# A change to a kernel

A Trainium2 kernel in raw Bass. Each change is traced through the code before it is run; then its result is given, and at the end why.

## The inputs

From the reference program:

~~~python
D_MODEL = 1024
BATCH = 1
SEQ = 1024
DEPTH = 2
GRID_W = 64
CTX_LEN = 256
N_MIXERS = 4
N_A = (DEPTH + 3) // N_MIXERS
N_B = (DEPTH + 2) // N_MIXERS
N_C = (DEPTH + 1) // N_MIXERS
N_D = DEPTH // N_MIXERS
EPS = 1e-6
ROPE_THETA = 10000.0
Q_BLOCK = 128
D_RNN = 1280
RG_BLOCKS = 8
RG_BW = D_RNN // RG_BLOCKS
RG_CONV = 4
RG_CONV_LEFT = 2
RG_C = 8.0
NA_HEADS = 16
NA_DH = D_MODEL // NA_HEADS
NA_KR = 8
NA_KC = 16
GQA_HEADS = 16
GQA_KV = 4
GQA_GROUP = GQA_HEADS // GQA_KV
GQA_DH = D_MODEL // GQA_HEADS
DIFF_HEADS = 8
DIFF_DH = D_MODEL // (2 * DIFF_HEADS)
D_FF = 2816
FFN_CONV = 3
kernel_name = 'hybrid_interleaved_diffusion_trunk'
_drawn_inputs = setup_inputs
def setup_inputs(seed: int = 0) -> dict:
    key = jax.random.key(seed)
    ks = iter(jax.random.split(key, 40))
    f32 = jnp.float32
    D = D_MODEL
    def nrm(shape, scale):
        return jax.random.normal(next(ks), shape, f32) * scale
    def gain(shape):
        return 1.0 + nrm(shape, 0.05)
    u = jax.random.uniform(next(ks), (N_A, 2, D_RNN), f32, 0.9, 0.999)
    return {
        'x': nrm((BATCH, SEQ, D), 1.0),
        'c': nrm((BATCH, D), 1.0),
        'ctx': nrm((BATCH, CTX_LEN, D), 1.0),
        'c_ctx': nrm((D,), 1.0),
        'mod_w': nrm((DEPTH, D, 6 * D), 0.5 * D ** -0.5),
        'mod_b': nrm((DEPTH, 6 * D), 0.02),
        'norm1_g': gain((DEPTH, D)),
        'norm2_g': gain((DEPTH, D)),
        'rg_w_in': nrm((N_A, D, 2 * D_RNN), D ** -0.5),
        'rg_conv_w': nrm((N_A, RG_CONV, D_RNN), RG_CONV ** -0.5),
        'rg_conv_b': nrm((N_A, D_RNN), 0.02),
        'rg_wa': nrm((N_A, 2, RG_BLOCKS, RG_BW, RG_BW), RG_BW ** -0.5),
        'rg_ba': nrm((N_A, 2, D_RNN), 0.02),
        'rg_wx': nrm((N_A, 2, RG_BLOCKS, RG_BW, RG_BW), RG_BW ** -0.5),
        'rg_bx': nrm((N_A, 2, D_RNN), 0.02),
        'rg_lam': jnp.log(u) - jnp.log1p(-u),
        'rg_w_out': nrm((N_A, D_RNN, D), D_RNN ** -0.5),
        'na_w_in': nrm((N_B, D, 3 * D), D ** -0.5),
        'na_rpb': nrm((N_B, NA_HEADS, 2 * NA_KR - 1, 2 * NA_KC - 1), 0.1),
        'na_w_out': nrm((N_B, D, D), D ** -0.5),
        'gqa_w_in': nrm((N_C, D, (GQA_HEADS + 2 * GQA_KV) * GQA_DH), D ** -0.5),
        'gqa_q_norm': gain((N_C, GQA_DH)),
        'gqa_k_norm': gain((N_C, GQA_DH)),
        'gqa_w_out': nrm((N_C, GQA_HEADS * GQA_DH, D), (GQA_HEADS * GQA_DH) ** -0.5),
        'diff_w_in': nrm((N_D, D, 3 * D), D ** -0.5),
        'diff_lq1': nrm((N_D, DIFF_DH), 0.1),
        'diff_lk1': nrm((N_D, DIFF_DH), 0.1),
        'diff_lq2': nrm((N_D, DIFF_DH), 0.1),
        'diff_lk2': nrm((N_D, DIFF_DH), 0.1),
        'diff_subln_g': gain((N_D, 2 * DIFF_DH)),
        'diff_w_out': nrm((N_D, D, D), D ** -0.5),
        'ffn_w_up': nrm((DEPTH, D, 2 * D_FF), D ** -0.5),
        'ffn_conv_w': nrm((DEPTH, FFN_CONV, 2 * D_FF), FFN_CONV ** -0.5),
        'ffn_conv_b': nrm((DEPTH, 2 * D_FF), 0.02),
        'ffn_w_down': nrm((DEPTH, D_FF, D), D_FF ** -0.5),
        'final_g': gain((D,)),
    }
def setup_inputs(seed=0):
    import zlib
    import numpy as np
    out = dict(_drawn_inputs(seed))
    spreads = {}
    factors = {'norm2_g': 2.751,
     'rg_conv_b': 2.989,
     'rg_ba': 31.759,
     'rg_bx': 8.0,
     'na_rpb': 41.196,
     'ffn_conv_b': 7.325}
    for name, (base, spread) in spreads.items():
        noise = np.random.default_rng([zlib.crc32(name.encode()), seed]).standard_normal(out[name].shape)
        drawn = base * np.exp(spread * noise) if base else spread * noise
        out[name] = jnp.asarray(drawn.astype(out[name].dtype))
    for name, factor in factors.items():
        out[name] = (out[name] * factor).astype(out[name].dtype)
    return out
~~~

## The kernel

This version passes the check below. Parts that the changes do not touch are left out, as marked.

~~~python
from contextlib import ExitStack
import concourse.bass as bass
from concourse import mybir
F32 = mybir.dt.float32
F32R = mybir.dt.float32r
ALU = mybir.AluOpType
ACT = mybir.ActivationFunctionType
AX_X = mybir.AxisListType.X
ds = bass.ds
P = 128
D = 1024
SEQ = 1024
CTX = 256
# ... lines 14 to 23 left out
DH = 64
# ... lines 25 to 27 left out
QC = 16
NCB = GW // QC
KC = 32
KC_AT = [min(max(QC * b - NA_KC // 2, 0), GW - KC) for b in range(NCB)]
QR = P // QC
NCH = 5
EPS = 1e-6
MASKED = -1.0e30
BANK = 512
# ... lines 37 to 65 left out
    def __init__(self, eng, sem, base=0):
        self.eng, self.sem, self.base, self.n = eng, sem, base, 0
# ... lines 68 to 74 left out
    def put(self, name, shape, dt=F32):
        n = 4
        for s in shape[1:]:
            n *= s
        t = self.nc.alloc_sbuf_tensor_at(name, shape, dt, offset=self.at)
        self.at += (n + 31) // 32 * 32
        return t
    def same_place(self):
        return Plan(self.nc, self.at)
def build(nc, t, out):
# ... lines 85 to 89 left out
    def sem(name):
        phase_sems.append(nc.alloc_semaphore(name))
        return phase_sems[-1]
# ... lines 93 to 97 left out
    m.sem = sem
# ... lines 99 to 104 left out
    m.ident = pl.put("ident", [P, P])
# ... lines 106 to 123 left out
    m.oT = [Plan(nc, ring_at + (2 + FIRST_PLACE[0]) % 3 * D * 4).put("oT0", [P, SEQ])]
    span = 3 * D * 4
    far = span - KR * P * 4
    m.oraw = [Plan(nc, ring_at + far * i).put(f"oraw{i}", [P, KR, P]) for i in range(2)]
    m.oH = [Plan(nc, ring_at + span + far * i).put(f"oH{i}", [P, KR, P], F32R) for i in range(2)]
    m.oL = [Plan(nc, ring_at + 2 * span + far * i).put(f"oL{i}", [P, KR, P], F32R) for i in range(2)]
    z_at = pl.at
    m.zH = pl.put("zH", [P, KD, TOK], F32R)
    m.zLraw = Plan(nc, pl.at).put("zLraw", [P, KD, TOK])
    m.zL = pl.put("zL", [P, KD, TOK], F32R)
    zp = Plan(nc, z_at)
    m.xraw = zp.put("xraw", [P, TOK // P, D])
    m.vraw = Plan(nc, ring_at + 2 * D * 4).put("vraw", [P, VT, P])
    m.masked = Plan(nc, ring_at + span + 2 * D * 4).put("masked", [P, (2 * NA_KR - 1) * KC])
    zp = Plan(nc, z_at)
    m.outT = zp.put("outT", [P, SEQ // P, D])
    arena = pl.at
    a = Plan(nc, arena)
    m.res = a.put("res", [P, KD, TOK])
    w = a.same_place()
    wp = a.same_place()
    m.rstd1 = wp.put("rstd1", [P, TOK])
    wp = [wp, wp, wp, Plan(nc, ring_at + span), Plan(nc, ring_at + 2 * span)]
    m.modring = [p.put(f"modring{i}", [P, MODG]) for i, p in enumerate(wp)]
    m.sq = w.put("sq", [P, 2, TOK])
    m.ztmp_p = Plan(nc, a.at).put("ztmp_p", [P, 2, BANK])
    tp = Plan(nc, a.at)
    m.sq_t = tp.put("sq_t", [P, 3, BANK])
    m.ztmp_t = tp.put("ztmp_t", [P, 2, BANK])
    w = a.same_place()
    m.G = w.put("G", [P, TOK])
    m.V = w.put("V", [P, TOK])
    m.hH = w.put("hH", [P, 2, TOK], F32R)
    m.hL = w.put("hL", [P, 2, TOK], F32R)
    m.acc = w.put("acc", [P, TOK])
    m.diag_p = w.put("diag_p", [P, BANK // P, P])
    w = Plan(nc, arena)
    m.qH, m.qL, m.kH, m.kL = [], [], [], []
    for i in range(2):
        if i == 1:
            m.vstage = w.same_place().put("vstage", [P, 8, BANK])
        m.qH.append(w.put(f"qH{i}", [P, SEQ], F32R))
        m.qL.append(w.put(f"qL{i}", [P, SEQ], F32R))
# ... lines 167 to 173 stand in the diff
    w = Plan(nc, arena)
    m.xH = w.put("xH", [P, TOK], F32R)
    m.x = Plan(nc, w.at).put("x", [P, TOK])
    m.xL = w.put("xL", [P, TOK], F32R)
    m.xrH = w.put("xrH", [P, TOK], F32R)
    m.xr = Plan(nc, w.at).put("xr", [P, TOK])
    m.xrL = w.put("xrL", [P, TOK], F32R)
    m.A2 = Plan(nc, w.at).put("A2", [P, TOK])
    m.xS = w.put("xS", [P, TOK], F32R)
    m.GG = w.put("GG", [P, TOK])
    m.A = w.put("A", [P, TOK])
    m.RT = [None, None, None, w.put("RT3", [P, TOK])]
    m.RT[0] = w.put("RT0", [P, TOK])
    m.RT[1] = w.put("RT1", [P, TOK])
    t_at = w.at
    m.T = w.put("T", [P, 4, TOK])
    m.RT[2] = w.put("RT2", [P, TOK])
    m.GG2 = Plan(nc, arena).put("GG2", [P, TOK])
    m.A3 = m.x
    wp = Plan(nc, arena + 2 * TOK * 4)
    m.o1H = wp.put("o1H", [P, KR, P], F32R)
    m.o1L = wp.put("o1L", [P, KR, P], F32R)
    m.o1raw = Plan(nc, modring_at).put("o1raw", [P, KR, P])
    wp = Plan(nc, t_at)
    m.yH9, m.yL8, m.yL9, m.yH8 = [wp.put(n, [P, TOK], F32R) for n in ("yH9", "yL8", "yL9", "yH8")]
    w.at = max(w.at, arena + (KD + 2) * TOK * 4 + 4 * 13 * P * 4)
    m.modrow = w.put("modrow", [P, BANK])
    sm = Plan(nc, nc.sbuf_usable_end // 32 * 32 - 64)
    m.rowstat = sm.put("rowstat", [P, 2, 8])
    m.ps = es.enter_context(nc.psum_tensor("ps", [P, 8 * BANK], F32))
    with es:
        run(setup)
        run(front)
        run(back)
def front(nc, m):
    norm2, norm1 = Pieces(nc, m, "n01", 0, 1, TOK, m.ztmp_p), Pieces(nc, m, "n10", 1, 0, TOK, m.ztmp_t)
    att = attention(nc, m, norm1)
    up = ffn(nc, m, 0, TOK, norm2, norm1, att)
    pr = rg_out(nc, m, norm2, up)
    rg = rglru(nc, m, pr)
# ... lines 214 to 249 left out
def mod_turn(nc, m):
    for b in range(4):
        last = nc.tensor.transpose(m.ps[:, MISC + b * P:MISC + (b + 1) * P], m.modrow[:, b * P:(b + 1) * P], m.ident[:, :])
# ... lines 253 to 269 left out
def setup(nc, m):
    t, sem, ps = m.t, m.sem, m.ps
    NT = TOK // P
    x_in = [sem(f"su_x_in{i}") for i in range(NT)]
# ... lines 274 to 298 left out
    def channels(name, a):
        out = []
        for k in range(a.shape[0]):
            for h in range(2):
# ... lines 303 to 309 left out
                out.append((m.vraw[at % P:at % P + 1, at // P, :].rearrange("a (b c) -> a b c", c=RB), half[:, P:RG_BW].unsqueeze(0)))
# ... lines 311 to 318 left out
    with nc.Block() as block:
        @block.sync
        def _(sp):
            for dst, a in first_dmas:
                sp.dma_start(dst, a).then_inc(first_in, 16)
            for i in range(NT):
# ... lines 325 to 337 left out
        def _(gp):
            mo = Order(gp, const)
            mo(nc.gpsimd.memset(m.ident[:, :], 0.0))
            mo(nc.gpsimd.affine_select(out=m.ident[:, :], in_=m.ident[:, :], compare_op=ALU.not_equal, fill=1.0, base=0,
# ... lines 342 to 358 left out
        def _(pe):
# ... lines 360 to 365 left out
            nc.tensor.transpose(ps[:, MISC:MISC + P], m.vraw[:, 0, :], m.ident[:, :]).then_inc(vec_T, 1)
            for i in range(NT):
# ... lines 368 to 370 left out
                for f in range(KD):
                    ins = nc.tensor.transpose(ps[:, x_bank(i) + f * P:x_bank(i) + f * P + P], m.xraw[:, i, f * P:(f + 1) * P], m.ident[:, :])
# ... lines 373 to 386 left out
            for i in range(1, VT):
                n = min(P, N_VEC - i * P)
                ins = nc.tensor.transpose(ps[:, VEC_BANK + (i - 1) * P:VEC_BANK + (i - 1) * P + n], m.vraw[0:n, i, :], m.ident[0:n, 0:n])
# ... lines 390 to 394 left out
        def _(act):
# ... lines 396 to 398 left out
            nc.scalar.activation(m.vec[:, 0:P], ps[:, MISC:MISC + P], ACT.Copy).then_inc(vec_ready, 1)
# ... lines 400 to 402 left out
            for i in range(NT):
                act.wait_ge(x_in[i], 16)
                nc.scalar.activation(m.zLraw[:, :, :].rearrange("p k n -> p (k n)")[:, i * D:(i + 1) * D], m.xraw[:, i, :], ACT.Square, accum_out=m.root[:, i:i + 1]).then_inc(summed, 1)
            act.wait_ge(summed, NT)
            act.wait_ge(const, 4)
            nc.scalar.activation(m.root[:, :], m.root[:, :], ACT.Sqrt, bias=m.eps[:, :], scale=1.0 / D).then_inc(rooted, 1)
# ... lines 409 to 411 left out
            ao(nc.scalar.activation(m.lru[:, 0, :], m.lru[:, 0, :], ACT.Exp, scale=-1.0))
# ... lines 413 to 415 left out
            nc.scalar.activation(m.lru[:, 3, :], m.lru[:, 2, :], ACT.Tanh, scale=0.5).then_inc(act_ln, 1)
            for i, (c, n) in enumerate(chunks(TOK)):
                act.wait_ge(spread, i + 1)
                nc.scalar.activation(m.rstd1[:, c:c + n], ps[:, RSTD_BANK + c:RSTD_BANK + c + n], ACT.Copy).then_inc(rstd_ready, 1)
            act.wait_ge(w_in_raw, 16 * HALF)
            act.wait_ge(mod_used, KD - 3)
            for n in range(2):
                nc.scalar.activation(m.wH[:, n, :], m.wraw[:, n, :], ACT.Copy).then_inc(w_high, 1)
            act.wait_ge(vec_T, 2)
            nc.scalar.activation(m.vec[:, P:N_VEC], ps[:, VEC_BANK:VEC_BANK + N_VEC - P], ACT.Copy).then_inc(vec_ready, 1)
        @block.vector
        def _(dve):
# ... lines 428 to 432 left out
            for i in range(NT):
                copy(i)
            dve.wait_ge(rooted, 1)
            nc.vector.reciprocal(m.root[:, :], m.root[:, :]).then_inc(inverted, 1)
            dve.wait_ge(inverted, 1)
            nc.vector.tensor_tensor(m.diag[:, :, :], m.ident[:, :].unsqueeze(1).to_broadcast([P, NT, P]),
                                    m.root[:, :].unsqueeze(2).to_broadcast([P, NT, P]), ALU.mult).then_inc(diagonal, 1)
# ... lines 440 to 442 left out
            dve.wait_ge(res_ready, NT)
# ... lines 444 to 460 left out
def lru_constants(nc, m, dve, vo, a_order, lru_ready, act_ln):
# ... lines 462 to 465 left out
    vo(nc.vector.reciprocal(r[4], r[4]))
    vo(nc.vector.scalar_tensor_tensor(out=r[3], in0=r[3], scalar=2.0, in1=r[4], op0=ALU.mult, op1=ALU.mult))
    vo(nc.vector.tensor_tensor(r[3], r[3], r[0], ALU.subtract))
    vo(nc.vector.reciprocal(r[1], r[1]))
# ... lines 470 to 477 left out
class Pieces:
    BANKS = (7, 6, 5)
    def __init__(self, nc, m, tag, l, which, ntok, ztmp):
# ... lines 481 to 485 left out
        self.scaled, self.high, self.low = [m.sem(f"{tag}_{n}") for n in ("scaled", "high", "low")]
# ... lines 487 to 496 left out
    def sums(self, pe, c, sq, squares, adds):
# ... lines 498 to 506 left out
    def root(self, act, c):
# ... lines 508 to 510 left out
        self.nc.scalar.activation(self.m.root[:, at // P:(at + n) // P], self.m.ps[:, b:b + n // P], ACT.Sqrt,
                                  bias=self.m.eps[:, :], scale=1.0 / D).then_inc(self.rooted, 1)
    def inverse(self, dve, c):
# ... lines 514 to 517 left out
        nc.vector.reciprocal(root, root).then_inc(self.inverted, 1)
# ... lines 519 to 521 left out
        nc.vector.tensor_tensor(m.diag_p[:, 0:n // P, :], m.ident[:, :].unsqueeze(1).to_broadcast([P, n // P, P]),
                                root.unsqueeze(2).to_broadcast([P, n // P, P]), ALU.mult).then_inc(self.diagonal, 1)
# ... lines 524 to 532 left out
    def place(self, q):
        c, k = divmod(q, KD)
        at, n = self.pieces[c]
        return c, k, at, n, 0 if at < SEQ else 1
    def z_high(self, act, q):
        m = self.m
        c, k, at, n, s = self.place(q)
        act.wait_ge(self.scaled, q + 1)
        self.nc.scalar.activation(m.zH[:, k, at:at + n], self.ztmp[:, q % 2, 0:n], ACT.Identity,
                                  bias=m.mod[:, self.l, s, self.shift + k:self.shift + k + 1]).then_inc(self.high, 1)
    def z(self, dve, q):
        nc, m = self.nc, self.m
        if q < self.n * KD:
# ... lines 546 to 549 left out
            nc.vector.scalar_tensor_tensor(out=self.ztmp[:, q % 2, 0:n], in0=m.res[:, k, at:at + n], scalar=m.gain[:, self.l, self.which, s, k:k + 1],
                                           in1=self.rstd(c), op0=ALU.mult, op1=ALU.mult).then_inc(self.scaled, 1)
# ... lines 552 to 578 left out
def rglru(nc, m, nxt):
    t, sem, ps = m.t, m.sem, m.ps
# ... lines 581 to 603 left out
    for h in range(2):
        for b in range(NB):
# ... lines 606 to 608 left out
            elif h == 0:
# ... lines 610 to 614 left out
    for kind, h, j in units:
        if kind in "xg":
            blocks.append((kind, h, j))
        elif kind == GATES[0]:
# ... lines 619 to 678 left out
    def gpsimd(gp):
# ... lines 680 to 685 left out
        def stack(h, b):
# ... lines 687 to 689 left out
            elif h > 0:
# ... lines 691 to 693 left out
        def whole(h, b):
# ... lines 695 to 697 left out
            elif tile(h, b) > 0:
# ... lines 699 to 704 left out
        def bias_rows(n):
            for q in range(8 * n, 8 * n + 8):
                first = min(max(q - NA_KC // 2, 0), GW - NA_KC)
                at = first - KC_AT[q // QC]
# ... lines 709 to 796 left out
    def place(q):
        c, k = divmod(q, KD)
# ... lines 799 to 804 left out
    def z_mid(act, q):
        z, gain, shift = z_terms(q)
        nc.scalar.activation(z, z, ACT.Identity, scale=gain, bias=shift).then_inc(z_mid_act, 1)
# ... lines 808 to 815 left out
    def z_high_part(act, q):
# ... lines 817 to 826 left out
        nc.scalar.activation(m.zH[:, k, at:at + n], z, ACT.Copy).then_inc(z_high, 1)
# ... lines 828 to 836 left out
    def scalar(act):
        def split(n):
# ... lines 839 to 844 left out
            if kind in "xg":
                nc.scalar.activation(m.wH[:, n % 3, :], m.wraw[:, n % 3, :], ACT.Copy).then_inc(w_high, 1)
            else:
                rows = P if kind == "main" else 3 * RB
                nc.scalar.activation(m.wH[0:rows, n % 3, 0:4 * RG_BW], m.wraw[0:rows, n % 3, 0:4 * RG_BW], ACT.Copy).then_inc(w_high, 1)
        def conv(h, j):
# ... lines 851 to 853 left out
            elif tile(h, j) > 0 and j < REM:
# ... lines 855 to 858 left out
            nc.scalar.activation(xbuf(j), src_of(("x", h, j)), ACT.Identity, scale=vcol(m, "rg_conv_w", 2 * KR + i),
                                 bias=vcol(m, "rg_conv_b", i)).then_inc(x_mid, 1)
            split(B[("x", h, j)] + 3)
        def high(h, j):
            act.wait_ge(x_conv, xn(h, j) + 1)
            nc.scalar.activation(xhigh(j), xbuf(j), ACT.Copy).then_inc(x_high, 1)
# ... lines 865 to 874 left out
        def gates(h, b):
            prior = (h, b - 1) if b > 0 else (h - 1, NB - 1)
            for n, kind in enumerate(GATES):
# ... lines 878 to 883 left out
                nc.scalar.activation(m.T[:, i, :], src_of((kind, h, b)), ACT.Tanh, scale=0.5,
# ... lines 885 to 887 left out
        def rest(h, b):
# ... lines 889 to 894 left out
            for i, kind in enumerate(KINDS):
                nc.scalar.activation(m.RT[i][rows, :], src[RB * i:RB * i + RB, :], ACT.Tanh, scale=0.5,
# ... lines 897 to 903 left out
        def decays(h, b, d):
# ... lines 905 to 915 left out
            nc.scalar.activation(a, tr, ACT.Exp, scale=lrucol(m, 2, i), bias=lrucol(m, 2, i)).then_inc(a_ready, 1)
        def squares(h, b, d):
# ... lines 918 to 921 left out
            nc.scalar.activation(tr, tr, ACT.Tanh, scale=lrucol(m, 0, i), bias=lrucol(m, 0, i)).then_inc(t2_ready, 1)
# ... lines 923 to 927 left out
        def last_high(j):
            act.wait_ge(y_product, 1 if j < REM else 2)
            act.wait_ge(scans, chain_at(1, NB - 1, 1) + 1 if j < REM else chain_at(1, REM, 0) + 1)
            nc.scalar.activation(m.yH8[:, :] if j < REM else m.yH9[:, :], gate_out(1, j), ACT.Copy).then_inc(y_high, 1)
# ... lines 932 to 946 left out
        for h in range(2):
            for b in range(NB):
# ... lines 949 to 951 left out
                rest(h, b)
# ... lines 953 to 962 left out
                elif h == 0:
# ... lines 964 to 994 left out
    def vector(dve):
        to = Order(dve, taps_order)
        do = Order(dve, dir_order)
        def split(n):
# ... lines 999 to 1005 left out
            elif kind == "main":
# ... lines 1007 to 1085 left out
        for h in range(2):
            for b in range(NB):
# ... lines 1088 to 1103 left out
                elif h == 0:
# ... lines 1105 to 1122 left out
                else:
                    nxt.w_low(dve, 1)
                    nxt.w_low(dve, 0)
# ... lines 1126 to 1130 left out
                    nxt.w_low(dve, 2)
# ... lines 1132 to 1163 left out
def rg_out(nc, m, norm, nxt):
    sem, ps = m.sem, m.ps
# ... lines 1166 to 1236 left out
    def w_high_of(act, mt):
# ... lines 1238 to 1241 left out
        elif mt == 1:
            act.wait_ge(rg.unit_done, rg.last_units[0] + 1)
            act.wait_ge(rg.whole_x, KR)
        elif mt == 2:
# ... lines 1246 to 1248 left out
        nc.scalar.activation(oH(mt), oraw(mt), ACT.Copy).then_inc(w_high, 1)
# ... lines 1250 to 1252 left out
    def high(act, k):
        act.wait_ge(y_in[k], 16)
        nc.scalar.activation(yH(k), m.zLraw[:, k, :], ACT.Copy).then_inc(y_high, 1)
# ... lines 1256 to 1296 left out
    def tensor(pe):
# ... lines 1298 to 1337 left out
        for c, (at, n) in enumerate(norm.pieces):
            for k in range(K):
                if c == 1 and k == 4:
                    norm.sums(pe, 0, last_sq(0), LAST + 1, LAST + 1)
                if c == 2 and k == 7:
                    norm.sums(pe, 1, last_sq(1), LAST + 2, LAST + 1)
# ... lines 1344 to 1386 left out
    part.w_high, part.w_low, part.high, part.low = w_high_of, w_low_of, high, low
    part.sync, part.scalar, part.gpsimd, part.tensor, part.vector = sync, scalar, gpsimd, tensor, vector
    return part
def project(nc, m, l, w, K, ntok, norm, nxt):
    sem, ps = m.sem, m.ps
# ... lines 1392 to 1428 left out
    def scalar(act):
        def high(mt):
# ... lines 1431 to 1433 left out
            nc.scalar.activation(m.oH[mt % 2][:, 0:K, :], m.oraw[mt % 2][:, 0:K, :], ACT.Copy).then_inc(w_high, 1)
# ... lines 1435 to 1445 left out
        for k in range(K):
# ... lines 1447 to 1449 left out
            nc.scalar.activation(yH(k)[:, 0:ntok], yraw(k), ACT.Copy).then_inc(y_high, 1)
# ... lines 1451 to 1471 left out
    def tensor(pe):
# ... lines 1473 to 1493 left out
        for c, (at, n) in enumerate(norm.pieces):
            for k in range(K):
                if c == 1 and k == 4:
                    norm.sums(pe, 0, last_sq(0), LAST + 1, LAST + 1)
                if c == 2 and k == 7:
                    norm.sums(pe, 1, last_sq(1), LAST + 2, LAST + 1)
# ... lines 1500 to 1503 left out
    def vector(dve):
        def w_low(mt):
            s = mt % 2
            dve.wait_ge(w_high, mt + 1)
            nc.vector.tensor_tensor(m.oL[s][:, 0:K, :], m.oraw[s][:, 0:K, :], m.oH[s][:, 0:K, :].bitcast(F32), ALU.subtract).then_inc(w_ready, 1)
# ... lines 1509 to 1526 left out
        w_low(0)
        for k in range(K):
            if k == 4:
                w_low(1)
            dve.wait_ge(y_high, k + 1)
            nc.vector.tensor_tensor(yL(k)[:, 0:ntok], yraw(k), yH(k)[:, 0:ntok].bitcast(F32), ALU.subtract).then_inc(y_ready, 1)
        for mt in range(KD - 2):
            add(mt)
            w_low(mt + 2)
# ... lines 1536 to 1551 left out
def ffn(nc, m, l, ntok, norm, tail, nxt):
    t, sem, ps = m.t, m.sem, m.ps
# ... lines 1554 to 1568 left out
    NG = KF // 2
# ... lines 1570 to 1573 left out
    BLOCKS = 6 * NG - 2
# ... lines 1575 to 1595 left out
        before = 2 if s == 0 else 1
# ... lines 1597 to 1602 left out
    def sync(sp):
# ... lines 1604 to 1617 left out
        for j in range(2):
            load("d", NG, j, slot(False, j), BLOCKS + j)
# ... lines 1620 to 1631 left out
    def tensor(pe):
# ... lines 1633 to 1637 left out
        def first_pair():
            for c, (at, n) in enumerate(norm.pieces):
                for u in range(2):
# ... lines 1641 to 1645 left out
                    for k in range(KD):
                        if (c, u) == (0, 0) and norm.n == 3:
                            if k == 1:
                                norm.spread(pe, 1)
                            if k == 5:
                                norm.sums(pe, 2, m.sq[:, (KD - 1) % 2, norm.pieces[2][0]:], KD + 2, KD)
                        if (c, u) == (0, 0) and norm.n == 2:
                            if k == 4:
                                norm.sums(pe, 1, m.sq[:, (KD - 1) % 2, norm.pieces[1][0]:], KD + 1, KD)
# ... lines 1655 to 1738 left out
        pe.wait_ge(w_ready, BLOCKS + 2)
        for c in range(tail.n):
            pe.wait_ge(h_ready, KF + c)
            for mt in range(KD):
                if (c, mt) == (1, LATE):
                    tail.sums(pe, 0, tail_sq(0, KD - 1), KD, KD)
                if KD * c + mt == KD + LATE + 3:
                    tail.spread(pe, 0)
                if (c, mt) == (2, 5):
                    tail.sums(pe, 1, tail_sq(1, KD - 1), 2 * KD, 2 * KD - 1)
                item(c, mt)
    def early_scalar(act):
        act.wait_ge(raw_in[0], 16)
        act.wait_ge(part.prev.unit_done, KD - 1)
        nc.scalar.activation(m.wH[:, place(0), :], m.wraw[:, place(0), :], ACT.Copy).then_inc(w_high, 1)
    def scalar(act):
        def split(first, i, u0, k, n=1):
            for k in range(k, k + n):
# ... lines 1757 to 1762 left out
                nc.scalar.activation(m.wH[:, place(s), :], m.wraw[:, place(s), :], ACT.Copy).then_inc(w_high, 1)
# ... lines 1764 to 1772 left out
        def group(part_, i, b0, u0, first):
# ... lines 1774 to 1776 left out
            for kind, j in part_:
                if kind != "d":
# ... lines 1779 to 1786 left out
                    nc.scalar.activation(dst[:, 0:ntok], src, ACT.Identity, scale=fcol(m, l, 1, col), bias=fcol(m, l, 3, col)).then_inc(mid, 1)
# ... lines 1788 to 1791 left out
                    else:
                        act.wait_ge(h_full, 2 * i + j + 1)
                        nc.scalar.activation(m.hH[:, j, 0:ntok], m.V[:, 0:ntok], ACT.Copy).then_inc(h_high, 1)
# ... lines 1795 to 1801 left out
        def last_unit(src, done, col):
            def high(n, at, end):
                act.wait_ge(h_full, KF + n)
                nc.scalar.activation(m.hH[:, 1, at:end], m.V[:, at:end], ACT.Copy).then_inc(h_high, 1)
            full = 0
            for c, (at, n) in enumerate(banks):
# ... lines 1808 to 1811 left out
                nc.scalar.activation(m.V[:, at:at + n], src[:, at:at + n], ACT.Identity, scale=fcol(m, l, 1, col), bias=fcol(m, l, 3, col)).then_inc(mid, 1)
# ... lines 1813 to 1990 left out
        for mt in range(KD):
            add(0, mt)
        for mt in range(4):
            add(1, mt)
        if tail.n == 3:
            nxt.early_vector(dve)
            add(1, 4)
            add(1, 5)
            tail.inverse(dve, 0)
            add(1, 6)
            add(1, 7)
            for mt in range(4):
                tail.z(dve, mt)
                add(2, mt)
            tail.z(dve, 4)
            for mt in range(4, KD):
                add(2, mt)
            tail.inverse(dve, 1)
        else:
            add(1, 4)
            tail.inverse(dve, 0)
            add(1, 5)
            add(1, 6)
            nxt.early_vector(dve, 0)
            add(1, 7)
            nxt.early_vector(dve, 1)
    part.mod_used = mod_used
    part.early_scalar, part.early_vector = early_scalar, early_vector
    part.sync, part.scalar, part.gpsimd, part.tensor, part.vector = sync, scalar, gpsimd, tensor, vector
    return part
def fcol(m, l, row, col):
    at = VEC_AT["ffn_conv_b"] + l * 2 * KF if row == 3 else VEC_AT["ffn_conv_w"] + (l * 3 + row) * 2 * KF
    return m.vec[:, ds(col + at, 1)]
def attention(nc, m, norm):
    t, sem, ps = m.t, m.sem, m.ps
    def place(i):
        return (i + FIRST_PLACE[0]) % 3
    raw_in = [sem("na_raw_in0"), sem("na_raw_in1")]
    w_high, w_ready = sem("na_w_high"), sem("na_w_ready")
    spilled, constants = sem("na_spilled"), sem("na_constants")
# ... lines 2031 to 2037 stand in the diff
    NT = NP * NR
    w_in = t["na_w_in"][0].rearrange("(k p) n -> p k n", p=P)
    part = Bag()
    SCALE = DH ** -0.5
    KEY_ROW = [0, 4]
    KEY_ROWS = [11, 12]
    LOCAL = [n * KC for n in KEY_ROWS]
    WIDTH = [n + CTX for n in LOCAL]
    S_BANK = [0, 2]
# ... lines 2047 to 2053 stand in the diff
    PER = len(PIECES)
    CUTS = [(2, 4), (8, 9), (11, 14), (16, 20), (24, 26), (28, 30), (32, 35), (40, 40)]
    FINISHED_AT = {0: 0, 2: 1, 3: 2, 5: 3, 6: 4}
    V_BANKS = (5, 6, 7, 0, 3, 1, 4, 2)
    ROUNDS = [[(0, tt, b) for tt, b in enumerate(V_BANKS)],
              [(0, 8, 5), (0, 9, 6)] + [(1, tt, b) for tt, b in enumerate(V_BANKS[2:])],
              [(1, 6, 5), (1, 7, 6), (1, 8, 7), (1, 9, 4)]]
    ITEMS = [item for items in ROUNDS for item in items]
    ROUND_AT = [0, 8, 16]
    ROUND_BLOCKS = [range(2, 6), range(6, 14), range(14, 18)]
    V_LAST = [blocks[-1] for blocks in ROUND_BLOCKS]
    N_FIRST = 18
    BLOCKS = N_FIRST + 2 * (NP - 1)
    LAST_BLOCK = 3 * KF
    LAST_UNIT = 2 * KF + KD * (KF // 2 - 1) + len(chunks(TOK)) - 1
    def where(g):
        i, it = divmod(g, NR)
        return i, it // 2, it % 2
    def chunk_list(h):
        a = LOCAL[h]
        return [(c, min(P, a - c)) for c in range(0, a, P)] + [(a, P), (a + P, P)]
    def grid(x):
        return x.rearrange("p (r c) -> p r c", c=GW)
    def block_done(eng, n):
        if n < 2:
            eng.wait_ge(kq_done, PER)
        elif n in V_LAST:
            eng.wait_ge(v_done, (8, 16, 20)[V_LAST.index(n)])
        elif n < N_FIRST:
            eng.wait_ge(v_block, n - 1 - sum(q < n for q in V_LAST))
        else:
            j = (n - N_FIRST) // 2 + 1
            eng.wait_ge(kq_done, PER * j + (3 if (n - N_FIRST) % 2 == 0 else 5))
    def evacuated(eng, e):
        if e % 2 == 0:
            eng.wait_ge(v_act, e // 2 + 1)
        else:
            eng.wait_ge(v_dve, e // 2 + 1)
    def sync(sp):
        def raw(n):
            if n >= BLOCKS:
# ... lines 2095 to 2104 left out
            elif n in ROUND_BLOCKS[1]:
# ... lines 2106 to 2111 left out
        def bias(s):
            if s >= NP * NCB:
                return
            i, cb = divmod(s, NCB)
            if s >= 2:
                sp.wait_ge(s_biased, 4 * (s - 1))
            for h in range(2):
                for q in range(QR):
                    r = QR * h + q
                    row = min(max(r - NA_KR // 2, 0), ROWS - NA_KR)
                    at, dr = (row - KEY_ROW[h]) * KC, row - r + NA_KR - 1
                    src = m.biasT[2 * i:2 * i + 2, QC * cb:QC * cb + QC, dr:dr + NA_KR, :].rearrange("h q r c -> q h (r c)")
                    sp.dma_start(m.bias[QC * q:QC * q + QC, s % 2, h, :, at:at + NA_KR * KC], src).then_inc(bias_in[s % 2], 16)
        def values(s):
            if s >= NP * NCB:
                return
            i, cb = divmod(s, NCB)
# ... lines 2129 to 2131 left out
            for a in range(4):
                sp.dma_start(m.v[KC * a:KC * a + KC, s % 3, :, :], lat[a, KC_AT[cb]:KC_AT[cb] + KC]).then_inc(v_in[s % 3], 16)
        def context(i):
            if i >= NP:
                return
            if i >= 2:
                sp.wait_ge(o_done, NR * (i - 1))
# ... lines 2139 to 2143 left out
        def store_o(i):
            sp.wait_ge(o_ready, NR * (i + 1))
            sp.dma_start(m.yT[i][:, 0:SEQ], m.oT[i % 2][:, :]).then_inc(o_out, 16)
# ... lines 2147 to 2161 left out
        for n in range(10, 18):
            raw(n)
        for e in range(8, 16):
            store_v(e)
        sp.wait_ge(part.prev.mod_used, 3 * KD)
        sp.wait_ge(v_out, 16 * 16)
        values(0)
        context(0)
        values(1)
        raw(18)
        raw(19)
        for e in range(16, 20):
            store_v(e)
        raw(20)
        raw(21)
        for s in range(NP * NCB):
            i, cb = divmod(s, NCB)
            bias(s + 2)
            if cb == 0 and i > 0:
                store_o(i - 1)
            if s + 2 == NP // 2 * NCB:
                sp.wait_ge(v_out, 16 * 20)
            values(s + 2)
            if cb == 0:
                context(i + 1)
            elif cb == 2:
                raw(22 + 2 * i)
            elif cb == 3:
                raw(23 + 2 * i)
        store_o(NP - 1)
        sp.wait_ge(o_out, 16 * NP)
    def w_low(gp, n):
        if n >= BLOCKS:
            return
        gp.wait_ge(w_high, n + 1)
        b = place(n % 3)
        nc.gpsimd.tensor_tensor(m.wL[:, b, :], m.wraw[:, place(n % 2), :], m.wH[:, b, :].bitcast(F32), ALU.subtract).then_inc(w_ready, 1)
    def early_gpsimd(gp):
        pass
    def early_vector(dve):
# ... lines 2202 to 2212 stand in the diff
        gp.wait_ge(spilled, 16 * KD)
# ... lines 2214 to 2228 stand in the diff
            if g == 0:
                evacuated(pe, 12)
                evacuated(pe, 15)
            else:
                pe.wait_ge(s_biased, 2 * g)
            pe.wait_ge(kq_low, PER * (i + 1))
            n, row = LOCAL[h], KEY_ROW[h]
            for j, (q, k) in enumerate(((m.qH, m.kH), (m.qH, m.kL), (m.qL, m.kH))):
                q, k = q[i % 2], k[i % 2]
                for where_ in ("local", "context"):
                    for hd in range(2):
                        p0, at = DH * hd, S_BANK[hd] * BANK
                        qs = q[p0:p0 + DH, (NCB * h + cb) * P:(NCB * h + cb + 1) * P]
                        if where_ == "local":
                            out = ps[:, at + BANK - n:at + BANK].rearrange("p (r c) -> p r c", c=KC)
                            ks = grid(k[p0:p0 + DH, 0:SEQ])[:, row:row + KEY_ROWS[h], KC_AT[cb]:KC_AT[cb] + KC]
                        else:
                            out = ps[:, at + BANK:at + BANK + CTX]
                            ks = k[p0:p0 + DH, SEQ:TOK]
                        ins = nc.tensor.matmul(out, qs, ks, start=(j == 0), stop=(j == 2))
            ins.then_inc(s_done, 1)
        def transpose(g, hd, c):
            at, n = chunk_list(g % 2)[c]
            to = T_BANK[hd] * BANK + c * P if c < MAIN else REST_AT + hd * P
# ... lines 2253 to 2259 stand in the diff
                    pe.wait_ge(*((pT_dve, g) if hd else (pT_act, 2 * g - 1)))
                for c in range(MAIN):
                    ins = transpose(g, hd, c)
                ins.then_inc(t_done, 1)
            if g == 0:
# ... lines 2265 to 2274 stand in the diff
            if g >= 1:
                pe.wait_ge(o_ready, g)
            if h == 0:
                pe.wait_ge(v_in[s % 3], 64 * (s // 3 + 1))
                if cb == 0:
                    pe.wait_ge(ctx_in[i % 2], 16 * (i // 2 + 1))
            pe.wait_ge(pT_dve, g + 1)
            pe.wait_ge(pT_act, 2 * g + 2)
            for c, (at, n) in enumerate(chunk_list(h)):
# ... lines 2284 to 2290 stand in the diff
                p, k = divmod(x, KD)
                kind, at, n = PIECES[p]
                b = N_FIRST + 2 * (j - 1) + (0 if kind == "k" else 1)
                if k == 0:
                    if p in (0, 3):
                        pe.wait_ge(w_ready, b + 1)
                    if (j, p) == (1, 0):
                        evacuated(pe, 18)
                    else:
                        pe.wait_ge(kq_low, PER * j + p)
                wH, wL = m.wH[:, place(b % 3), k * P:(k + 1) * P], m.wL[:, place(b % 3), k * P:(k + 1) * P]
                for i, (w, z) in enumerate(((wH, m.zH), (wH, m.zL), (wL, m.zH))):
                    ins = nc.tensor.matmul(ps[:, FILL_BANK * BANK:FILL_BANK * BANK + n], w, z[:, k, at:at + n],
                                           start=(k == 0 and i == 0), stop=(k == KD - 1 and i == 2))
                if k == KD - 1:
                    ins.then_inc(kq_done, 1)
        def first_pair():
            for c, (at, n) in enumerate(norm.pieces):
                for u in range(2 if c < 2 else 1):
                    if c == 0:
                        pe.wait_ge(w_ready, u + 1)
                        pe.wait_ge(part.prev.item_added, 2 * KD + 3 * (u + 1))
                    if (c, u) == (0, 1):
                        norm.spread(pe, 2)
                    for k in range(KD):
                        if (c, u) == (0, 0):
                            if k == 1:
                                norm.spread(pe, 1)
                            if k == 5:
                                norm.sums(pe, 2, m.sq_t[:, (3 * KD - 1) % 3, :], 3 * KD, 3 * KD - 2)
                        if u == 0:
                            norm.wait_z(pe, c, k)
                        ins = piece_steps(nc, m, 3 * u, c, at, n, k, m.wH[:, place(u), :], m.wL[:, place(u), :])
                    ins.then_inc(kq_done, 1)
        def v_round(x, blocks):
            items, at = ROUNDS[x], ROUND_AT[x]
            per = 1 if x == 1 else 2
            for n in blocks:
                pe.wait_ge(w_ready, n + 1)
                for q in range(per):
                    k = per * (n - ROUND_BLOCKS[x][0]) + q
                    for e, (hf, tt, b) in enumerate(items):
                        if k == 0:
                            if x == 0 and b < 5:
                                pe.wait_ge(kq_low, [bank for _, _, _, bank in FIRST_PIECES].index(b) + 1)
                            elif x > 0:
# ... lines 2337 to 2353 left out
        for g in range(NT):
            i, it = divmod(g, NR)
            w = (it + 1) % NR
            j = i + 1 if w else i + 2
            a0 = CUTS[w - 1][1] if w else 0
            a1, b1 = CUTS[w]
            if g + 1 < NT:
                scores(g + 1)
            if j < NP:
                fill(j, a0, a1)
            if g >= 1:
                values(g - 1)
            turn(g)
            if j < NP:
                fill(j, a1, b1)
        values(NT - 1)
    def split(act, n):
        if n >= BLOCKS:
            return
        act.wait_ge(raw_in[n % 2], 16 * (n // 2 + 1))
        if n == 0:
            act.wait_ge(part.prev.unit_done, LAST_UNIT)
        elif n < 3:
            act.wait_ge(part.prev.item_done, 3 * KD)
        else:
            block_done(act, n - 3)
        nc.scalar.activation(m.wH[:, place(n % 3), :], m.wraw[:, place(n % 2), :], ACT.Copy).then_inc(w_high, 1)
    def early_scalar(act):
        split(act, 0)
    def piece(j, p):
        kind, at, n, b = FIRST_PIECES[p] if j == 0 else (*PIECES[p], FILL_BANK)
        high, low = ((m.kH, m.kL) if kind == "k" else (m.qH, m.qL))
        high, low, src = high[j % 2][:, at:at + n], low[j % 2][:, at:at + n], ps[:, b * BANK:b * BANK + n]
        if kind == "q":
            high, low = [x.rearrange("p (b r c) -> p r b c", b=NCB, c=QC) for x in (high, low)]
            src = src.rearrange("p (r b c) -> p r b c", b=NCB, c=QC)
        return kind, high, low, src
    def scalar(act):
        def exp(g, hd):
            act.wait_ge(s_biased, 2 * g + hd + 1)
            s = m.S[:, g % 2, hd, 0:WIDTH[g % 2]]
            nc.scalar.activation(s, s, ACT.Exp, scale=-1.0, bias=m.rowstat[:, g % 2, hd:hd + 1],
                                 accum_out=m.rowstat[:, g % 2, 2 + hd:3 + hd]).then_inc(exp_done, 1)
        def turned(g):
# ... lines 2398 to 2404 stand in the diff
            if (j, p) == (1, 0):
                act.wait_ge(v_out, 16 * len(ITEMS))
            nc.scalar.activation(dst, src, ACT.Copy, scale=SCALE if kind == "k" else 1.0).then_inc(kq_high, 1)
        def v_copy(x):
            for e in range(ROUND_AT[x], ROUND_AT[x] + len(ROUNDS[x]), 2):
                act.wait_ge(v_done, e + 1)
                if x > 0:
                    act.wait_ge(v_out, 16 * ROUND_AT[x])
                b = ITEMS[e][2]
                nc.scalar.activation(m.vstage[:, e % 8, :], ps[:, b * BANK:(b + 1) * BANK], ACT.Copy).then_inc(v_act, 1)
        norm.z_high(act, 4)
        split(act, 1)
        norm.z_high(act, 5)
        norm.z_high(act, 6)
        norm.root(act, 2)
        for q in range(7, norm.n * KD):
            norm.z_high(act, q)
            if q == 12:
                split(act, 2)
        act.wait_ge(spilled, 16 * KD)
        for p in range(PER):
            high(0, p)
        for n in range(3, 8):
            split(act, n)
        v_copy(0)
        for n in range(8, 16):
            split(act, n)
        v_copy(1)
        split(act, 16)
        split(act, 17)
        split(act, 18)
        exp(0, 0)
        exp(0, 1)
        split(act, 19)
        v_copy(2)
        for g in range(NT):
            i, it = divmod(g, NR)
            if g + 1 < NT:
                exp(g + 1, 0)
                exp(g + 1, 1)
            if it in FINISHED_AT and i + 1 < NP:
                high(i + 1, FINISHED_AT[it])
            turned(g)
            if it == 1:
                split(act, 20 + 2 * i)
            elif it == 4:
                split(act, 21 + 2 * i)
    def vector(dve):
        def bias_and_max(g, hd):
            i, cb, h = where(g)
            s = g // 2
            if hd == 0:
                dve.wait_ge(s_done, g + 1)
                if h == 0:
                    dve.wait_ge(bias_in[s % 2], 256 * (s // 2 + 1))
            at, n = S_BANK[hd] * BANK + BANK - LOCAL[h], WIDTH[h]
            nc.vector.tensor_tensor_reduce(m.S[:, g % 2, hd, 0:n], ps[:, at:at + n], m.bias[:, s % 2, h, hd, 0:n], -1.0, 3.0e38, ALU.add, ALU.min,
# ... lines 2462 to 2468 stand in the diff
        def out(g):
            i, cb, h = where(g)
# ... lines 2471 to 2478 stand in the diff
            if kind == "k":
                nc.vector.scalar_tensor_tensor(out=dst, in0=src, scalar=SCALE, in1=high.bitcast(F32), op0=ALU.mult, op1=ALU.subtract).then_inc(kq_low, 1)
            else:
                nc.vector.tensor_tensor(dst, src, high.bitcast(F32), ALU.subtract).then_inc(kq_low, 1)
        def v_copy(x):
            for e in range(ROUND_AT[x] + 1, ROUND_AT[x] + len(ROUNDS[x]), 2):
                dve.wait_ge(v_done, e + 1)
                if x > 0:
                    dve.wait_ge(v_out, 16 * ROUND_AT[x])
                b = ITEMS[e][2]
                nc.vector.tensor_copy(m.vstage[:, e % 8, :], ps[:, b * BANK:(b + 1) * BANK]).then_inc(v_dve, 1)
        for q in range(5, 8):
            norm.z(dve, q)
        norm.inverse(dve, 2)
        for q in range(8, norm.n * KD + 1):
            norm.z(dve, q)
        dve.wait_ge(spilled, 16 * KD)
        for p in range(PER):
            low(0, p)
        v_copy(0)
        v_copy(1)
        bias_and_max(0, 0)
        bias_and_max(0, 1)
        v_copy(2)
        inverse(0)
        for g in range(NT):
            i, it = divmod(g, NR)
            if g + 1 < NT:
                bias_and_max(g + 1, 0)
                bias_and_max(g + 1, 1)
            if it in FINISHED_AT and i + 1 < NP:
                low(i + 1, FINISHED_AT[it])
            if g >= 1:
                out(g - 1)
            turned(g)
            if g + 1 < NT:
                inverse(g + 1)
        out(NT - 1)
    part.early_scalar, part.early_gpsimd, part.early_vector = early_scalar, early_gpsimd, early_vector
    part.sync, part.scalar, part.gpsimd, part.tensor, part.vector = sync, scalar, gpsimd, tensor, vector
    return part
def final(nc, m, norm):
    ps = m.ps
    normed, turned, low_half, high_half, stored = [m.sem("fin_" + n) for n in ("normed", "turned", "low_half", "high_half", "stored")]
    part = Bag()
    NT = SEQ // P
# ... lines 2525 to 2529 left out
    def scaled(dve, q):
        c, k = divmod(q, KD)
# ... lines 2532 to 2535 left out
    def early_vector(dve, q):
        scaled(dve, q)
    def sync(sp):
        for i in range(NT):
# ... lines 2540 to 2542 left out
        sp.wait_ge(stored, 16 * NT)
# ... lines 2544 to 2547 left out
    def tensor(pe):
        def turn(i):
# ... lines 2550 to 2555 left out
            for k in range(KD):
                ins = nc.tensor.transpose(ps[:, half(i) + k * P:half(i) + (k + 1) * P], m.res[:, k, i * P:(i + 1) * P], m.ident[:, :])
            ins.then_inc(turned, 1)
        norm.sums(pe, 1, m.sq_t[:, (2 * KD - 1) % 3, :], 2 * KD, 2 * KD - 1)
        turn(0)
        norm.spread(pe, 1)
        for i in range(1, NT):
            turn(i)
    def scalar(act):
        norm.root(act, 1)
        for i in range(NT):
            act.wait_ge(turned, i + 1)
            nc.scalar.activation(m.outT[:, i, 0:BANK], ps[:, half(i):half(i) + BANK], ACT.Copy).then_inc(low_half, 1)
    def vector(dve):
# ... lines 2570 to 2572 left out
        for q in range(2, KD):
            scaled(dve, q)
        norm.inverse(dve, 1)
        for i in range(PER):
            out(i)
            scaled(dve, KD + 2 * i)
            scaled(dve, KD + 2 * i + 1)
        for i in range(PER, NT):
# ... lines 2581 to 2604 left out
~~~

## The check

Each version is built for the chip and then run in the instruction-level simulator with its race detector on. The run must end, and the outputs must be finite and agree with the reference within bounds. A version can fail by a data race, a semaphore race, a deadlock, NaN or inf, wrong values, a read of memory that it has not written, or a refusal by the build. The simulator fills memory that was never written with NaN and refuses most reads of bytes that still belong to an earlier tile.

## Change 1, to the kernel above

~~~diff
--- before.py
+++ after.py
@@ -167,7 +167,9 @@
         m.kH.append(w.put(f"kH{i}", [P, TOK], F32R))
         m.kL.append(w.put(f"kL{i}", [P, TOK], F32R))
     m.S = w.put("S", [P, 2, 2, NCH * P])
-    m.pT = w.put("pT", [P, 2, NCH, P])
+    m.pT = w.put("pT", [P, 2, NCH - 1, P])
+    m.rest = w.put("rest", [P, 2, 3 * P])
+    m.share = w.put("share", [P, 2, P])
     m.bias = w.put("bias", [P, 2, 2, 2, NCH * P])
     m.oT.append(w.put("oT1", [P, SEQ]))
     assert w.at <= nc.sbuf_usable_end // 32 * 32 - 64
@@ -2031,7 +2033,7 @@
     kq_done, kq_high, kq_low = [sem("na_" + n) for n in ("kq_done", "kq_high", "kq_low")]
     v_block, v_done, v_act, v_dve, v_out = [sem("na_" + n) for n in ("v_block", "v_done", "v_act", "v_dve", "v_out")]
     v_in, ctx_in, bias_in = [sem(f"na_v_in{i}") for i in range(3)], [sem(f"na_ctx_in{i}") for i in range(2)], [sem(f"na_bias_in{i}") for i in range(2)]
-    s_done, s_biased, exp_done, recip, scaled = [sem("na_" + n) for n in ("s_done", "s_biased", "exp_done", "recip", "scaled")]
+    s_done, s_biased, exp_done, recip = [sem("na_" + n) for n in ("s_done", "s_biased", "exp_done", "recip")]
     t_done, pT_act, pT_dve, o_done, o_ready, o_out = [sem("na_" + n) for n in ("t_done", "pT_act", "pT_dve", "o_done", "o_ready", "o_out")]
     NP = KD
     NR = 2 * NCB
@@ -2047,7 +2049,8 @@
     MAIN = BANK // P
     T_BANK = [4, 5]
     REST_AT = 6 * BANK
-    O_AT = 6 * BANK + 2 * P
+    SHARE_AT = 6 * BANK + 2 * P
+    O_AT = 6 * BANK + 3 * P
     FILL_BANK = 7
     PIECES = [("k", 0, BANK), ("k", BANK, BANK), ("k", SEQ, CTX), ("q", 0, BANK), ("q", BANK, BANK)]
     FIRST_PIECES = [("k", 0, BANK, 0), ("q", 0, BANK, 3), ("k", BANK, BANK, 1), ("q", BANK, BANK, 4), ("k", SEQ, CTX, 2)]
@@ -2202,11 +2205,6 @@
         dve.wait_ge(w_high, 1)
         nc.vector.tensor_tensor(m.wL[:, place(0), :], m.wraw[:, place(0), :], m.wH[:, place(0), :].bitcast(F32), ALU.subtract).then_inc(w_ready, 1)
     def gpsimd(gp):
-        def scale(g):
-            gp.wait_ge(recip, g + 1)
-            for hd in range(2):
-                x = m.S[:, g % 2, hd, 0:WIDTH[g % 2]]
-                nc.gpsimd.tensor_scalar(x, x, m.rowstat[:, g % 2, 4 + hd:5 + hd], None, ALU.mult).then_inc(scaled, 1)
         w_low(gp, 1)
         w_low(gp, 2)
         gp.wait_ge(norm.low, norm.n * KD)
@@ -2214,15 +2212,8 @@
         for h in range(2):
             nc.gpsimd.memset(m.bias[:, :, h, :, 0:LOCAL[h]], MASKED).then_inc(constants, 1)
             nc.gpsimd.memset(m.bias[:, :, h, :, LOCAL[h]:WIDTH[h]], 0.0).then_inc(constants, 1)
-        for n in range(3, 20):
+        for n in range(3, BLOCKS):
             w_low(gp, n)
-        for g in range(NT):
-            i, it = divmod(g, NR)
-            scale(g)
-            if it == 1:
-                w_low(gp, 20 + 2 * i)
-            elif it == 4:
-                w_low(gp, 21 + 2 * i)
     def tensor(pe):
         def scores(g):
             i, cb, h = where(g)
@@ -2253,7 +2244,7 @@
             return nc.tensor.transpose(ps[0:n, to:to + P], m.S[:, g % 2, hd, at:at + n], m.ident[:, :])
         def turn(g):
             for hd in range(2):
-                pe.wait_ge(scaled, 2 * g + hd + 1)
+                pe.wait_ge(exp_done, 2 * g + hd + 1)
                 if g == 0:
                     evacuated(pe, (19, 16)[hd])
                 else:
@@ -2265,10 +2256,10 @@
                 evacuated(pe, 17)
             else:
                 pe.wait_ge(pT_act, 2 * g)
-                pe.wait_ge(o_ready, g)
             for hd in range(2):
-                ins = transpose(g, hd, MAIN)
-            ins.then_inc(t_done, 1)
+                transpose(g, hd, MAIN)
+            pe.wait_ge(recip, g + 1)
+            nc.tensor.transpose(ps[:, SHARE_AT:SHARE_AT + P], m.share[:, g % 2, :], m.ident[:, :]).then_inc(t_done, 1)
         def values(g):
             i, cb, h = where(g)
             s = g // 2
@@ -2284,7 +2275,7 @@
                 v = m.v[0:n, s % 3, KEY_ROW[h] // 4 + c, :] if at < LOCAL[h] else m.vctx[:, i % 2, (at - LOCAL[h]) // P, :]
                 for hd in range(2):
                     p0 = DH * hd
-                    ins = nc.tensor.matmul(ps[p0:p0 + DH, O_AT:O_AT + P], v[:, p0:p0 + DH], m.pT[0:n, hd, c, :], start=(c == 0), stop=(c == NCH - 1))
+                    ins = nc.tensor.matmul(ps[p0:p0 + DH, O_AT:O_AT + P], v[:, p0:p0 + DH], (m.pT[0:n, hd, c, :] if c < MAIN else m.rest[0:n, g % 2, hd * P:(hd + 1) * P]), start=(c == 0), stop=(c == NCH - 1))
             ins.then_inc(o_done, 1)
         def fill(j, lo, hi):
             for x in range(lo, hi):
@@ -2398,7 +2389,7 @@
             act.wait_ge(t_done, 3 * g + 1)
             nc.scalar.activation(m.pT[:, 0, 0:MAIN, :].rearrange("p c q -> p (c q)"), ps[:, T_BANK[0] * BANK:(T_BANK[0] + 1) * BANK], ACT.Copy).then_inc(pT_act, 1)
             act.wait_ge(t_done, 3 * g + 3)
-            nc.scalar.activation(m.pT[:, :, MAIN, :], ps[:, REST_AT:REST_AT + 2 * P].rearrange("p (h q) -> p h q", h=2), ACT.Copy).then_inc(pT_act, 1)
+            nc.scalar.activation(m.rest[:, g % 2, :], ps[:, REST_AT:REST_AT + 3 * P], ACT.Copy).then_inc(pT_act, 1)
         def high(j, p):
             kind, dst, _, src = piece(j, p)
             act.wait_ge(kq_done, PER * j + p + 1)
@@ -2462,7 +2453,8 @@
                                            m.rowstat[:, g % 2, hd:hd + 1]).then_inc(s_biased, 1)
         def inverse(g):
             dve.wait_ge(exp_done, 2 * g + 2)
-            nc.vector.reciprocal(m.rowstat[:, g % 2, 4:6], m.rowstat[:, g % 2, 2:4]).then_inc(recip, 1)
+            nc.vector.reciprocal(m.share[:, g % 2, :].rearrange("p (h d) -> p h d", h=2),
+                                 m.rowstat[:, g % 2, 2:4].unsqueeze(2).to_broadcast([P, 2, DH])).then_inc(recip, 1)
         def turned(g):
             dve.wait_ge(t_done, 3 * g + 2)
             nc.vector.tensor_copy(m.pT[:, 1, 0:MAIN, :].rearrange("p c q -> p (c q)"), ps[:, T_BANK[1] * BANK:(T_BANK[1] + 1) * BANK]).then_inc(pT_dve, 1)
@@ -2471,8 +2463,8 @@
             dve.wait_ge(o_done, g + 1)
             if g % NR == 0 and i >= 2:
                 dve.wait_ge(o_out, 16 * (i - 1))
-            nc.vector.tensor_copy(grid(m.oT[i % 2][:, :])[:, QR * h:QR * h + QR, QC * cb:QC * cb + QC],
-                                  ps[:, O_AT:O_AT + P].rearrange("p (r c) -> p r c", c=QC)).then_inc(o_ready, 1)
+            sums, share = [x.rearrange("p (r c) -> p r c", c=QC) for x in (ps[:, O_AT:O_AT + P], m.rest[:, g % 2, 2 * P:3 * P])]
+            nc.vector.tensor_tensor(grid(m.oT[i % 2][:, :])[:, QR * h:QR * h + QR, QC * cb:QC * cb + QC], sums, share, ALU.mult).then_inc(o_ready, 1)
         def low(j, p):
             kind, high, dst, src = piece(j, p)
             dve.wait_ge(kq_high, PER * j + p + 1)
~~~

### Trace

**Step 1. Hunks in order.**
- Layout: `m.pT` shrinks to 4 chunks. `m.rest` [P,2,384] and `m.share` [P,2,128] are new, and `m.bias` and `oT1` move up.
- Semaphores: `scaled` is dropped.
- PSUM bank 6: rest at columns 0..255, share at 256..383, and O moves from 256 to 384..511.
- GpSimd: `scale(g)` goes, and `w_low` runs straight over 3..BLOCKS-1.
- `turn`: waits `exp_done` instead of `scaled`. `pe.wait_ge(o_ready, g)` is removed, and a `recip` wait and a share transpose are added.
- `values`: chunk 4 is read from `m.rest[g % 2]`.
- ACT `turned`: one 384-column copy into `m.rest`.
- `inverse`: writes a broadcast reciprocal into `m.share`.
- `out`: multiplies PSUM O by the share in `m.rest`.

**Step 2. Space.** Old attention plan from `arena`: q/k 36864, S 10240, pT 5120, bias 20480, oT1 4096, total 76800. New: pT 4096, rest 3072, share 1024, total 79872. The RG plan reaches max(15·5120, 10·5120+26624) = 77824, and `modrow` adds 2048, giving 79872. The passing kernel already places a buffer ending at that byte, below `rowstat`. The attention assert therefore holds if that earlier plan stays clear of the 64-byte tail, as a passing layout must.

**Step 3. Moved buffers against older ones.** `rest` and `share` occupy 51200..55296, inside the FFN's `hH`. PE's last reads of `hH` precede its attention work, and `share` is first written after `exp_done` 2, which depends on PE scores. `bias` now ends at 75776, over `acc`. Its memsets wait for `norm.low` and `spilled`, after the residual additions. `oT1` covers `diag_p` and `modrow`, but its first write is `out(8)`, after `o_done` 9 on PE. No early write appears.

**Step 4. Arithmetic.** `share[query, hd*64+d] = 1/sum[hd]`. Its transpose puts head and d on partitions and query on columns. The O matmul uses partitions `DH*hd` and the same query columns. Both operands of `out` are rearranged with `c=QC`, so they pair correctly. Normalising after the value product is the same mathematics. Unnormalised sums have at most 640 weights of at most 1, so nothing overflows.

**Step 5. Operand rules and initialised bytes.** `out` has one PSUM input and one SBUF input, within the skill's limit of one PSUM tensor for VectorE. For h=0, LOCAL is 352, with chunks 128, 128, 96, 128, 128. For h=1, 384 gives five full chunks. Chunk 4 always has n=128, so both rest transposes fill 128 rows, as does the share transpose. The ACT read of 384 columns is fully written. The O accumulation group completes before any transpose clears the bank's written-bits, because PE matmuls run in order.

**Step 6. GpSimd.** BLOCKS = 18+14 = 32. The old loop covered 3..19, then 20..31, and the new one covers the same set in order. `w_low(20)` waits `w_high` 21. `split(20)` waits the completion of block 17, the last reader of that wL slot. At n=31, split waits block 28. No slot is overwritten early, and no remaining printed wait names the attention `scaled`.

**Step 7. Can the new waits cycle?** `turn(0)` needs `exp_done` 1 and 2, then `recip` 1. DVE runs `bias_and_max(0,*)`, `v_copy(2)`, `inverse(0)`, and PE has already issued the value rounds. `turn(g)` needs `recip` g+1, supplied by `inverse(g)` at the end of DVE iteration g-1. That follows `turned(g-1)`, which PE supplied in its previous iteration. The waits progress, through g=63 as well.

**Step 8. Reuse of `share` and `rest`.** `inverse(g+2)` follows DVE `turned(g+1)`, which waits `t_done` 3g+5. That exceeds 3g+3, where the share transpose of g ended. ACT rewrites `rest[g%2]` after `t_done` 3g+9. PE gets there only after `values(g+1)`, which waited `o_ready` g+1, so `out(g)` has finished reading. `out(g)` sees the ACT write through `pT_act` 2g+2, then PE, then `o_done` g+1. Both double buffers are covered.

**Step 9. S after removal of scaling.** PE now reads S directly after ACT's exp through `exp_done` 2g+hd+1. `bias_and_max(g+2,0)` waits `s_done` g+3, issued on PE after all of `turn(g)`. That closes the write-after-read.

**Step 10. Does another wait replace the removed `o_ready`?** Take g=1. PE performs `scores(2)`, part of a fill, `values(0)`, then `turn(1)`. `values(0)` writes bank 6 columns 384..511 and increments `o_done` to 1. DVE can then run `out(0)`, reading those PSUM columns on all partitions.
- `turn(1)` waits `exp_done` 3 and 4, which ACT raises before that point.
- The T-bank guards are `pT_act` 1 and `pT_dve` 1, from copies of g=0. `values(0)` has already required `pT_dve` 1 and `pT_act` 2.
- Before the rest transposes PE waits `pT_act` 2, already met.
- Before the share transpose it waits `recip` 2, from `inverse(1)` at the end of DVE iteration 0.

DVE's iteration 1 is `bias_and_max(2,*)`, perhaps `low`, `out(0)`, `turned(1)`. `out(0)` lies after `inverse(1)`, so `recip` 2 says nothing about it. PE may write bank 6 columns 0..383 while `out(0)` reads columns 384..511.

**Step 11. Middle and last trips.** At g=32, `turn(32)` waits `pT_act` 64 and `recip` 33, while `out(31)` follows `inverse(32)`. At g=63, `recip` 64 precedes `out(62)` likewise. The surviving `o_ready` wait in `values(g)` comes after `turn(g)`, so it does not order `turn(g)` after `out(g-1)`. ACT's rest copy of g, released by `t_done` 3g+3, is also unordered with `out(g-1)` in the same bank.

**Step 12. Does disjointness save it?** The Trainium skill's page on PSUM says that accesses by two engines to one bank and 32-partition quadrant collide even at different columns, and must be semaphore-guarded. Both touch all four quadrants of bank 6. Disjoint columns give no protection. DVE has two head-wide `bias_and_max` operations ahead of `out`, so the read can readily land on PE's rest transposes.

**Step 13. Forecast.** Values, space, waits and buffer reuse hold up. The expected first failure is the PSUM bank 6 conflict between PE's rest or share transposes of g and DVE's `out(g-1)`, with ACT against DVE as a second pair. What remains uncertain is how strictly the detector treats disjoint columns.

Verdict before the run: it fails with a data race (chance of passing: 14 in 100).

### Result

The version failed with a data race.

~~~text
PsumBankConflict: PSUM bank conflict (core 0): DVE READ(ps) and the earlier PE WRITE(ps) both use PSUM bank 6, partitions 0-31, and nothing orders them: the earlier instruction is PE instruction #8443 and engine DVE is only synchronized with PE instructions through #8432.
Prior Instruction I-11131 :  PE Matmult wait:S[na_recip]>=2 out=[dt.float32@ps_set+3328:[[4096, 128], [1, 128]]] in=[dt.float32@ident_50_set:[[128, 128], [1, 128]], dt.float32@share_109_set+128:[[256, 128], [1, 128]]] start_tensor_calc=True stop_tensor_calc=True is_transpose=True tile_size=(128, 128) tile_position=(0, 0)  update:S[na_t_done]++1
Current Instruction I-18900 : DVE TensorTensor wait:S[na_o_done]>=1 out=[dt.float32@oT0_66_set:[[1024, 128], [64, 8], [1, 16]]] in=[dt.float32@ps_set+3456:[[4096, 128], [1, 128]], dt.float32@rest_108_set+256:[[768, 128], [1, 128]]] op=AluOpType.mult  update:S[na_o_ready]++1
~~~

## Trying a fix

Step 10 found this fault: the `recip` 2 transpose of `turn(1)` writes `ps+3328`, `SHARE_AT`, while `out(0)`, released by `o_done` 1, reads `ps+3456`, `O_AT`. Restoring `pe.wait_ge(o_ready, g)` before the rest transposes orders these accesses and also ACT's copy in bank 6.

~~~diff
--- before.py
+++ after.py
@@ -2257,4 +2257,5 @@
             else:
                 pe.wait_ge(pT_act, 2 * g)
+                pe.wait_ge(o_ready, g)
             for hd in range(2):
                 transpose(g, hd, MAIN)
~~~

For g of 1 or more, `out(g-1)` now ends before any rest or share transpose of g. It needs `values(g-1)` and `scores(g+1)`, both issued on PE before `turn(g)`, and precedes DVE's `turned(g)`, so no cycle appears. ACT's copy follows `t_done` 3g+3 and inherits the order. No space or count changes. The remaining risk is a later fault that the early stop hid, perhaps in left-out lines that relied on GpSimd's pace. Chance of passing: 88 in 100.

The patched version passed the check.

The pass confirms that ordering the bank 6 transposes of g after `out(g-1)` removes the conflict; the patched version was not run on a chip. The patch cures the fault. It gives up the overlap of the rest and share transposes with that read, while the main transposes may still run ahead. It leaves the `o_ready` wait in `values(g)` redundant. The share transpose and the broadcast reciprocal stay.

## Why change 1 failed

The bank 6 accesses of PE and DVE have to be ordered by bank and quadrant, whatever their columns, as the PSUM page of the Trainium skill states. Before the change, the `o_ready` wait in `turn` gave that order.

A chip would be exposed too: two engines that overlap in time on one bank and quadrant raise `PSUM_COLLISION`, and the colliding reader mostly gets wrong data. No version was run on a chip, so whether these two overlap in time there is not known.

The trace in hindsight. The forecast was right. Steps 10 and 12 decided it, and both hold. The result settles step 13's doubt about disjoint columns: they are reported. The ACT pair of step 11 is not in the message; the code leaves it unordered in the failing version, and the patched version orders it. Step 2's "as a passing layout must" says too much: no printed line refuses an overlap of `modrow` with `rowstat`. What settles the space is that the build got past the attention assert. Step 3's "after the residual additions" rests in part on lines not printed.

To carry over. When a change removes a semaphore wait or adds a PSUM access, list the reads and writes of PE, ACT and DVE by bank and 32-partition quadrant, not by column. For each pair of engines on one bank and quadrant, check that the later access waits for an increment that comes from the earlier access or from an instruction ordered after it. Here `recip` is raised before the read, so it gives no order.
